# A change to a kernel

A Trainium2 kernel in Tile for eight cores. Each change is traced through the code before it is run; then its result is given, and at the end why.

## The inputs

From the reference program:

~~~python
D_MODEL = 2048
BATCH = 1
SEQ = 256
DEPTH = 1
MIX_WIDTH = D_MODEL
FOURIER_WIDTH = MIX_WIDTH // 2
N_FOURIER_GROUPS = 4
FOURIER_GROUP_DIM = FOURIER_WIDTH // N_FOURIER_GROUPS
ATTN_WIDTH = MIX_WIDTH - FOURIER_WIDTH
HEAD_DIM = 128
N_HEADS = ATTN_WIDTH // HEAD_DIM
WINDOW_DILATIONS = ((128, 1), (512, 4), (2048, 16))
D_FF = 4 * D_MODEL
IN_WIDTH = FOURIER_WIDTH + 3 * ATTN_WIDTH
RMS_EPS = 1e-6
kernel_name = "hybrid_fourier_dilated_alibi_block"
_drawn_inputs = setup_float32
def setup_float32(seed: int = 0) -> dict:
    key = jax.random.key(0)
    ks = jax.random.split(key, 10)
    f32 = jnp.float32
    x = jax.random.normal(ks[0], (BATCH, SEQ, D_MODEL), f32)
    norm_mix_g = 1.0 + 0.02 * jax.random.normal(ks[1], (DEPTH, D_MODEL), f32)
    w_in = jax.random.normal(ks[2], (DEPTH, D_MODEL, IN_WIDTH), f32) * D_MODEL ** -0.5
    w_fourier = jax.random.normal(ks[3], (DEPTH, N_FOURIER_GROUPS, FOURIER_GROUP_DIM, FOURIER_GROUP_DIM), f32) * FOURIER_GROUP_DIM ** -0.5
    w_out = jax.random.normal(ks[4], (DEPTH, MIX_WIDTH, D_MODEL), f32) * MIX_WIDTH ** -0.5
    norm_mlp_g = 1.0 + 0.02 * jax.random.normal(ks[5], (DEPTH, D_MODEL), f32)
    w_up = jax.random.normal(ks[6], (DEPTH, D_MODEL, D_FF), f32) * D_MODEL ** -0.5
    w_down = jax.random.normal(ks[7], (DEPTH, D_FF, D_MODEL), f32) * D_FF ** -0.5
    norm_final_g = 1.0 + 0.02 * jax.random.normal(ks[8], (D_MODEL,), f32)
    return {"x": x, "norm_mix_g": norm_mix_g, "w_in": w_in, "w_fourier": w_fourier,
            "w_out": w_out, "norm_mlp_g": norm_mlp_g, "w_up": w_up, "w_down": w_down,
            "norm_final_g": norm_final_g}
def setup_float32(seed=0):
    import zlib
    import numpy as np
    out = dict(_drawn_inputs(seed))
    spreads = {}
    factors = {'norm_mix_g': 4.899, 'norm_mlp_g': 3.251, 'norm_final_g': 2.863}
    for name, (base, spread) in spreads.items():
        noise = np.random.default_rng([zlib.crc32(name.encode()), seed]).standard_normal(out[name].shape)
        drawn = base * np.exp(spread * noise) if base else spread * noise
        out[name] = __import__('jax').numpy.asarray(drawn.astype(out[name].dtype))
    for name, factor in factors.items():
        out[name] = (out[name] * factor).astype(out[name].dtype)
    return out
def setup_inputs():
    return {k: jnp.asarray(v).astype(jnp.bfloat16) for k, v in setup_float32(0).items()}
~~~

## The kernel

This version passes the check below.

~~~python
import math
from contextlib import ExitStack
import ml_dtypes
import numpy as np
import concourse.bass as bass
from concourse import mybir
from concourse.kernels.custom_comms.mesh import tile_mesh_reducescatter_device
from concourse.libnrt import logical_to_physical_core_id, PhysicalAddress
from concourse.replica_groups import get_dma_mask_from_physical
F32 = mybir.dt.float32
BF16 = mybir.dt.bfloat16
ALU = mybir.AluOpType
ACTF = mybir.ActivationFunctionType
AX = mybir.AxisListType
ENG = mybir.EngineType
EPS = 1e-6
SEQ = 256
ACT_SET = 6
GROUPS = [list(range(8))]
def input_shard_spec():
    c8 = ("core_a", "core_b", "hbm")
    cols = ("hbm", "core_a", "core_b")
    return {
        "x": (None, None, "hbm"),
        "norm_mix_g": (None, "hbm"),
        "w_in": (None, "hbm", None),
        "w_fourier": (None, ("core_a", "core_b"), None, "hbm"),
        "w_out": (None, None, cols),
        "norm_mlp_g": (None, cols),
        "w_up": (None, None, c8),
        "w_down": (None, c8, None),
    }
def _tables():
    s = np.arange(SEQ)
    ang = 2.0 * np.pi * ((s[:, None] * s[None, :]) % SEQ) / SEQ
    cs = np.stack([np.cos(ang) / 16.0, np.sin(ang) / 16.0], axis=1)
    cs = cs[:128]
    dist = np.abs(s[:, None] - s[None, :])
    count = (dist <= 64).astype(np.float64) + (dist % 4 == 0) + (dist % 16 == 0)
    bias = np.empty((8, 128, 2, SEQ))
    for h in range(8):
        b = np.where(count > 0, (2.0 ** -(h + 1)) * dist, 1e30)
        bias[h] = b.reshape(2, 128, SEQ).transpose(1, 0, 2)
    count = count.reshape(2, 128, SEQ).transpose(1, 0, 2)
    bf = ml_dtypes.bfloat16
    return (
        np.ascontiguousarray(cs).astype(bf),
        np.ascontiguousarray(bias).astype(bf),
        np.ascontiguousarray(count).astype(np.uint8),
    )
def kernel(tc, ins, outs):
    nc = tc.nc
    with (
        tc.sbuf_pool(name="sb", bufs=1) as sb,
        tc.psum_pool(name="ps", bufs=1) as ps,
    ):
        _body(tc, nc, ins, outs[0], sb, ps)
def _body(tc, nc, ins, out, sb, ps):
    pe, act, dve, pool, sp = nc.tensor, nc.scalar, nc.vector, nc.gpsimd, nc.sync
    def T(shape, name, dtype=BF16):
        return sb.tile(shape, dtype, name=name)
    def P(bank, shape, dtype=F32):
        return ps.tile(shape, dtype, name=f"p{bank}", tag=f"bank{bank}")
    def after(dma, *insts):
        for i in insts:
            tc.add_manual_dep(
                dma.ins,
                i.ins.name,
                mybir.DependencyInfo(mybir.DependencyClass.Sync, mybir.DependencyReason.DATA),
                reason="load pacing",
            )
        return dma
    cs_d, bias_d, cnt_d = (
        nc.inline_tensor(t, name=n) for t, n in zip(_tables(), ("cs_tab", "bias_tab", "cnt_tab"))
    )
    x = T([128, 2, 1024], "x")
    xT = T([128, 8, SEQ], "xT")
    grow = T([32, 128], "grow")
    gT = T([128, 10], "gT", F32)
    ident = T([128, 128], "ident")
    ident32 = T([128, 128], "ident32", F32)
    ones = T([128, 128], "ones")
    ones32 = T([128, 128], "ones32", F32)
    wq, wk, wu_, wv = (T([128, 8, 256], n) for n in ("wq", "wk", "wu_", "wv"))
    bias = T([128, 2, SEQ], "bias")
    cnt = T([128, 2, SEQ], "cnt", mybir.dt.uint8)
    cs = T([128, 2, 2, SEQ], "cs")
    wf = T([128, 2, 128], "wf")
    wo = T([128, 16, 256], "wo")
    wup = T([128, 2, 4, 2, 1024], "wup")
    wdn = T([128, 4, 8, 512], "wdn")
    g3 = T([64, 512], "g3")
    ssp = T([128, 4], "ssp", F32)
    ssall = T([128, 8, 4], "ssall", F32)
    r_q = T([128, SEQ], "r_q", F32)
    r_k = T([128, SEQ], "r_k", F32)
    r_u = T([128, 2, SEQ], "r_u")
    r_v = T([128, 2, 128], "r_v")
    yf_all = T([128, 8, SEQ], "yf_all")
    ya_all = T([128, 8, SEQ], "ya_all")
    hg_all = [T([128, 8, SEQ], f"hg_all{i}") for i in range(2)]
    ss2_all = T([128, 8, 2], "ss2_all", F32)
    hsel = T([128, 2, 2048], "hsel")
    rs = [T([128, 512], f"rs{c}") for c in range(4)]
    dn0 = T([128, 2048], "dn0")
    f0 = T([64, 512], "f0")
    FIN = ((0, 256), (256, 512))
    fin = [[T([64, 8, b - a], f"fin{t}{a}") for a, b in FIN] for t in range(2)]
    shared1 = [ssall, r_q, r_k, r_u, r_v, yf_all, ya_all, *hg_all, ss2_all]
    shared2 = [*rs, *fin[0], *fin[1]]
    NAMES1 = ["ss", "q", "k", "u", "v", "yf0", "yf1", "ya0", "ya1", "h00", "h01", "h1", "ss2"]
    NAMES2 = ["rs0", "rs1", "rs2", "rs30", "rs31", "rs32", "f0", "f10", "f11", "f12", "f13"]
    S = {}
    def exchanges(names, shared):
        S.clear()
        S.update((n, i) for i, n in enumerate(names))
        return tc.collective(
            replica_groups=GROUPS, shared_outs=[t[:] for t in shared], sems=len(names)
        )
    with tc.manual_schedule(), ExitStack() as stack:
        cc = stack.enter_context(exchanges(NAMES1, shared1))
        def gather(name, dst, src, wait=True):
            inc = cc.remote_dma_broadcast_einops(
                dst, src, remote_sem=cc.sems[S[name]], repeat="R p f -> S p R f"
            )
            if wait:
                cc.wait_inc(cc.sems[S[name]], inc, acquire=[dst])
            return inc
        def a2a(name, dst, src, pattern):
            return cc.remote_dma_broadcast_einops(
                dst, src, remote_sem=cc.sems[S[name]], rearrange=pattern
            )
        chain = []
        def ld(out_, in_, *gates, depth=0):
            i = sp.dma_start(out=out_, in_=in_)
            g = list(gates)
            if depth and len(chain) >= depth:
                g.append(chain[-depth])
            after(i, *g)
            chain.append(i)
            return i
        act.add_instruction(
            mybir.InstLoadActFuncSet(act_func_set_id=ACT_SET, name=nc.get_next_instruction_name())
        )
        xv = ins["x"][0].rearrange("(t p) (h d) -> h p t d", p=128, h=2)
        sp.dma_start(out=x[:, :, 0:512], in_=xv[0])
        act.dma_start(out=x[:, :, 512:1024], in_=xv[1])
        act.dma_start(out=grow[0:8, :], in_=ins["norm_mix_g"].rearrange("o (k p) -> (o k) p", p=128))
        pid_s = sp.partition_id()
        pair_s = sp.snap(pid_s // 2)
        wi = ins["w_in"][0].rearrange("(k p) c -> p k c", p=128)
        wov = ins["w_out"][0].rearrange("(k p) c -> p k c", p=128)
        wupv = ins["w_up"][0].rearrange("(h q c p) f -> p c q h f", h=2, q=4, c=2, p=128)
        wdv = ins["w_down"][0].rearrange("(k p) (c n) -> p c k n", p=128, c=4)
        def load_w(tile, base, *gates, k=slice(0, 8), **kw):
            return ld(tile[:, k, :], wi[:, k, bass.ds(pair_s * 256 + base, 256)], *gates, **kw)
        def load_wo(q, *gates, **kw):
            ld(wo[:, q * 4:q * 4 + 4, :], wov[:, q * 4:q * 4 + 4, :], *gates, **kw)
        def load_up(c, q, h, *gates, **kw):
            ld(wup[:, c, q, h, :], wupv[:, c, q, h, :], *gates, **kw)
        KH = (slice(0, 4), slice(4, 8))
        for kh in KH:
            load_w(wq, 1024, k=kh)
        g3r = T([4, 512], "g3r")
        grow2 = T([2, 128], "grow2")
        sp.dma_start(out=grow2[:], in_=ins["norm_mlp_g"].rearrange("o (k p) -> (o k) p", p=128))
        sp.dma_start(out=g3r[:], in_=ins["norm_final_g"].rearrange("(c f) -> c f", c=4))
        warm = T([128, 512], "warm")
        dve.memset(warm[:], 0.0)
        def fill(bank, n, cols=512):
            p = P(bank, [128, 512])
            for _ in range(n):
                pe.matmul(p[:, 0:cols], lhsT=warm[:, 0:128], rhs=warm[:, 0:cols], start=True, stop=True)
        fill(7, 5)
        pool.memset(ones32[:], 1.0)
        epst = T([128, 1], "epst", F32)
        dve.memset(epst[:], EPS)
        dve.memset(ones[:], 1.0)
        pid_v = dve.partition_id()
        par_v = dve.snap(pid_v % 2)
        oth_v = dve.snap((pid_v + 1) % 2)
        quart_v = dve.snap(pid_v // 2)
        pool.affine_select(
            out=ident32[:], in_=ones32[:], pattern=[[-1, 128]], compare_op=ALU.is_equal,
            fill=0.0, base=0, channel_multiplier=1,
        )
        dve.tensor_copy(ident[:], ident32[:])
        sel = T([128, 68], "sel")
        dve.memset(sel[:], 0.0)
        e16 = T([128, 16], "e16", F32)
        dve.tensor_reduce(e16[:], ident32[:].rearrange("p (r a) -> p a r", a=16), AX.X, ALU.add)
        dve.tensor_copy(sel[:].rearrange("p (a c) -> p a c", c=4)[:, 0:16, 3], e16[:])
        b16 = T([64, 16], "b16", F32)
        dve.tensor_reduce(b16[:], ident32[0:64, 0:64].rearrange("p (a c) -> p a c", c=4), AX.X, ALU.add)
        e4 = T([4, 16, 4], "e4")
        dve.tensor_copy(e4[:], ident[0:4, 0:4].rearrange("p (o c) -> p o c", o=1).to_broadcast([4, 16, 4]))
        gsum = T([64, 16, 4], "gsum", F32)
        dve.tensor_copy(gsum[:], b16[:].rearrange("p (a o) -> p a o", o=1).to_broadcast([64, 16, 4]))
        def inv_sqrt(dst, ssum):
            n = dst.shape[0]
            act.activation(dst[:], ssum[:], ACTF.Ln, scale=1.0 / 2048.0, bias=epst[0:n, :])
            act.activation(dst[:], dst[:], ACTF.Exp, scale=-0.5)
        scr = T([128, 1024], "scr")
        scr2 = T([128, 1024], "scr2")
        def sq_act(t, h):
            act.activation(
                scr[:, 0:512], x[:, t, h * 512:(h + 1) * 512], ACTF.Square,
                accum_out=ssp[:, 2 * h + t:2 * h + t + 1],
            )
        gps = P(6, [128, 16], BF16)
        xps = [P(0, [128, 4, SEQ], BF16), P(1, [128, 2, SEQ], BF16), P(2, [128, 2, SEQ], BF16)]
        xps_k = [xps[0][:, k, :] for k in range(4)] + [xps[1 + k // 2][:, k % 2, :] for k in range(4)]
        def xtrans(k):
            for t in range(2):
                pe.transpose(
                    xps_k[k][:, t * 128:(t + 1) * 128], x[:, t, k * 128:(k + 1) * 128], ident[:]
                )
        def xt_dve(k):
            return dve.tensor_scalar(xT[:, k, :], xps_k[k], gT[:, k:k + 1], None, ALU.mult)
        for k in range(4):
            xtrans(k)
        g_tr = pe.transpose(gps[:, 0:8], grow[0:8, :], ident[0:8, 0:8])
        for k in range(4, 8):
            xtrans(k)
        def sq_dve(t, h):
            return dve.scalar_tensor_tensor(
                scr2[:, 0:512], x[:, t, h * 512:(h + 1) * 512], 1.0, x[:, t, h * 512:(h + 1) * 512],
                ALU.mult, ALU.mult, accum_out=ssp[:, 2 * h + t:2 * h + t + 1],
            )
        for h in range(2):
            sq_act(0, h)
            sq_ev = sq_dve(1, h)
        gather("ss", ssall[:], ssp[:])
        dve.tensor_copy(gT[:, 0:8], gps[:, 0:8])
        for k in range(4):
            xt_dve(k)
        for k in range(4, 8):
            act.activation(xT[:, k, :], xps_k[k], ACTF.Copy, scale=gT[:, k:k + 1])
        load_w(wk, 2048, g_tr, k=KH[0])
        load_w(wk, 2048, k=KH[1])
        for kh in KH:
            load_w(wu_, 0, k=kh, depth=4)
        ld(wf[:], ins["w_fourier"][0, 0].rearrange("(k p) e -> p k e", p=128), depth=4)
        ld(cs[:, 0], cs_d[:], depth=4)
        ld(bias[:], bias_d[bass.ds(pid_s, 1)].rearrange("o p t k -> (o p) t k"), depth=4)
        sst = T([128, 4], "sst", F32)
        dve.tensor_tensor(sst[:], ssall[:, 0, :], ssall[:, 1, :], ALU.add)
        dve.tensor_tensor(sst[:, 0:2], sst[:, 0:2], sst[:, 2:4], ALU.add)
        inv = T([128, 2], "inv", F32)
        inv_sqrt(inv, sst[:, 0:2])
        dinv = T([128, 2, 128], "dinv", F32)
        dve.tensor_scalar(dinv[:, 0, :], ident32[:], inv[:, 0:1], None, ALU.mult)
        act.activation(dinv[:, 1, :], ident32[:], ACTF.Copy, scale=inv[:, 1:2])
        xres = T([128, 2, 256], "xres")
        dve.tensor_copy(xres[:], x[:, :, bass.ds(quart_v * 256, 256)])
        KO = (0, 1, 2, 3, 4, 5, 6, 7)
        def proj_j(p, w, j, ks=KO):
            for k in ks:
                i = pe.matmul(
                    p[:, j, :], lhsT=w[:, k, j * 128:(j + 1) * 128], rhs=xT[:, k, :],
                    start=(k == 0), stop=(k == 7),
                )
            return i
        def send(*items):
            for arm in tc.SwitchCoreId([ENG.Pool], n=128):
                base = arm.logical - arm.logical % 8
                rank = arm.logical % 8
                peer = logical_to_physical_core_id(base + (rank ^ 1))
                pa = PhysicalAddress.from_phys(peer)
                mask = get_dma_mask_from_physical(arm.pa.phys, peer)
                for name, dst, src in items:
                    cc.remote_dma(
                        dst[:], src(1 - rank % 2), remote_sem=cc.sems[S[name]],
                        pid=pa.pnc, routing_id=pa.rid, dma_engine_mask=mask,
                    )
            for name, dst, _ in items:
                cc.wait_inc(cc.sems[S[name]], 16, acquire=[dst[:]])
        q_ps = P(3, [128, 2, SEQ])
        for k in (0, 4, 1, 2, 5, 3, 6, 7):
            for j in range(2):
                pe.matmul(
                    q_ps[:, j, :], lhsT=wq[:, k, j * 128:(j + 1) * 128], rhs=xT[:, k, :],
                    start=(k == 0 and j == 0), stop=(k == 7 and j == 1),
                )
        for sgn in range(2):
            act.activation(
                cs[:, 1].rearrange("p n (k a) -> p n k a", a=2)[:, :, :, sgn],
                cs[:, 0].rearrange("p n (k a) -> p n k a", a=2)[:, :, :, sgn],
                ACTF.Copy, scale=1.0 - 2.0 * sgn,
            )
        k_ps = P(2, [128, 2, SEQ])
        proj_j(k_ps, wk, 0, KO[:4])
        ips = P(6, [128, SEQ])
        pe.matmul(
            ips[:], lhsT=ones32[:], rhs=dinv[:].rearrange("p t c -> p (t c)"), start=True, stop=True
        )
        invb = T([128, 1, SEQ], "invb", F32)
        dve.tensor_copy(invb[:, 0, :], ips[:])
        q_own, q_snd, k_own, k_snd = (T([128, 1, SEQ], n, F32) for n in ("q_own", "q_snd", "k_own", "k_snd"))
        qs = -(128.0 ** -0.5)
        dve.scalar_tensor_tensor(q_snd[:], q_ps[:, bass.ds(oth_v, 1), :], qs, invb[:], ALU.mult, ALU.mult)
        dve.scalar_tensor_tensor(q_own[:], q_ps[:, bass.ds(par_v, 1), :], qs, invb[:], ALU.mult, ALU.mult)
        proj_j(k_ps, wk, 0, KO[4:])
        k_mm = proj_j(k_ps, wk, 1)
        load_w(wv, 3072, k=slice(0, 2), depth=4)
        load_w(wv, 3072, k_mm, k=slice(2, 4))
        k_ev = dve.tensor_tensor(k_snd[:], k_ps[:, bass.ds(oth_v, 1), :], invb[:], ALU.mult)
        dve.tensor_tensor(k_own[:], k_ps[:, bass.ds(par_v, 1), :], invb[:], ALU.mult)
        load_w(wv, 3072, k=KH[1])
        ld(cnt[:], cnt_d[:])
        load_wo(0)
        u_ps = P(4, [128, 2, SEQ])
        um = T([128, 2, SEQ], "um")
        for j in range(2):
            proj_j(u_ps, wu_, j)
        um_ev = act.activation(um[:], u_ps[:], ACTF.Copy)
        load_wo(1, um_ev)
        load_wo(2)
        load_wo(3)
        send(("q", r_q, lambda o: q_snd[:, 0, :]), ("k", r_k, lambda o: k_snd[:, 0, :]))
        qT = T([128, SEQ], "qT", F32)
        kT = T([128, SEQ], "kT", F32)
        dve.tensor_tensor(qT[:], q_own[:, 0, :], r_q[:], ALU.add)
        dve.tensor_tensor(kT[:], k_own[:, 0, :], r_k[:], ALU.add)
        s_ps = [P(t, [128, SEQ]) for t in range(2)]
        def soft_exp(t):
            act.activation(p_[:, t, :], s_sb[:, t, :], ACTF.Exp, scale=-1.0, bias=nm[:, t:t + 1])
        nm = T([128, 2], "nm", F32)
        den = T([128, 2], "den", F32)
        s_sb = T([128, 2, SEQ], "s_sb", F32)
        p_ = T([128, 2, SEQ], "p_")
        pm = T([128, 2, SEQ], "pm")
        pn = T([128, 2, SEQ], "pn")
        for t in range(2):
            pe.matmul(s_ps[t][:], lhsT=qT[:, t * 128:(t + 1) * 128], rhs=kT[:], start=True, stop=True)
            dve.tensor_tensor_reduce(
                s_sb[:, t, :], s_ps[t][:], bias[:, t, :], 1.0, 3.0e38, ALU.add, ALU.min, nm[:, t:t + 1]
            )
            if t == 0:
                soft_exp(t)
        send(("u", r_u, lambda o: um[:]))
        uT = T([128, 2, SEQ], "uT")
        uT_ev = dve.tensor_tensor(uT[:], um[:], r_u[:], ALU.add)
        ab_ps = P(5, [128, 2, 256])
        for m in range(2):
            for n in range(2):
                for k in range(2):
                    pe.matmul(
                        ab_ps[:, m, n * 128:(n + 1) * 128], lhsT=cs[:, k, n, m * 128:(m + 1) * 128],
                        rhs=wf[:, k, :], start=(k == 0), stop=(k == 1),
                    )
        ab = T([128, 2, 256], "ab")
        act.activation(ab[:, :, 0:128], ab_ps[:, :, 0:128], ACTF.Copy)
        act.activation(ab[:, :, 128:256], ab_ps[:, :, 128:256], ACTF.Copy, scale=-1.0)
        soft_exp(1)
        for t in range(2):
            dve.scalar_tensor_tensor(
                pm[:, t, :], p_[:, t, :], 1.0, cnt[:, t, :], ALU.mult, ALU.mult,
                accum_out=den[:, t:t + 1],
            )
            dve.reciprocal(den[:, t:t + 1], den[:, t:t + 1])
            dve.tensor_scalar(pn[:, t, :], pm[:, t, :], den[:, t:t + 1], None, ALU.mult)
        v_snd = T([128, 2, 128], "v_snd")
        v = T([128, 2, 128], "v")
        v_ps = [P(7, [128, 256]), P(3, [128, 256])]
        def values(t):
            for k in range(8):
                pe.matmul(
                    v_ps[t][:], lhsT=xT[:, k, t * 128:(t + 1) * 128], rhs=wv[:, k, :],
                    start=(k == 0), stop=(k == 7),
                )
            return dve.tensor_scalar(
                v_snd[:, t, :], v_ps[t][:, bass.ds(oth_v * 128, 128)], inv[:, t:t + 1], None, ALU.mult
            )
        load_up(0, 0, 0, uT_ev)
        values(0)
        pq_ps = P(2, [128, 2, 256])
        pq = T([128, 2, 256], "pq")
        for t in range(2):
            for m in range(2):
                pe.matmul(
                    pq_ps[:, t, :], lhsT=uT[:, m, t * 128:(t + 1) * 128], rhs=ab[:, m, :],
                    start=(m == 0), stop=(m == 1),
                )
        for t in range(2):
            act.activation(pq[:, t, :], pq_ps[:, t, :], ACTF.Copy, scale=inv[:, t:t + 1])
        values(1)
        send(("v", r_v, lambda o: v_snd[:]))
        TOK = (slice(0, 128), slice(128, 256))
        yf_ps = P(0, [128, SEQ])
        for t in range(2):
            for n in range(2):
                i = pe.matmul(
                    yf_ps[:], lhsT=pq[:, t, n * 128:(n + 1) * 128], rhs=cs[:, t, n, :],
                    start=(t == 0 and n == 0), stop=(t == 1 and n == 1),
                )
                yf_mm = i if t + n == 0 else yf_mm
        ld(wup[:, 0, 0, 1, 0:512], wupv[:, 0, 0, 1, 0:512], yf_mm)
        yf = T([128, SEQ], "yf")
        act.activation(yf[:], yf_ps[:], ACTF.Copy)
        for t in range(2):
            gather(f"yf{t}", yf_all[:, :, TOK[t]], yf[:, TOK[t]])
        pt_ps = [P(1, [128, 2, 128], BF16), P(2, [128, 2, 128], BF16)]
        o_ps = [P(0, [128, 128]), P(2, [128, 128])]
        pT = [T([128, 2, 128], f"pT{t}") for t in range(2)]
        ya = T([128, SEQ], "ya")
        for t in range(2):
            for kt in range(2):
                pe.transpose(pt_ps[t][:, kt, :], pn[:, t, kt * 128:(kt + 1) * 128], ident[:])
        dve.tensor_copy(pT[0][:], pt_ps[0][:])
        act.activation(pT[1][:], pt_ps[1][:], ACTF.Copy)
        for t in range(2):
            dve.scalar_tensor_tensor(
                v[:, t, :], v_ps[t][:, bass.ds(par_v * 128, 128)], inv[:, t:t + 1], r_v[:, t, :],
                ALU.mult, ALU.add,
            )
        h_ps = [[P(4, [128, 128])[:], P(5, [128, 128])[:]]]
        h1 = P(6, [128, SEQ])
        h_ps.append([h1[:, TOK[0]], h1[:, TOK[1]]])
        for c in range(2):
            for t in range(2):
                pe.matmul(
                    h_ps[c][t], lhsT=xres[:, t, c * 128:(c + 1) * 128], rhs=ident[:],
                    start=(c == 0 or t == 0), stop=False,
                )
        for t in range(2):
            for kt in range(2):
                pe.matmul(o_ps[t][:], lhsT=v[:, kt, :], rhs=pT[t][:, kt, :], start=(kt == 0), stop=(kt == 1))
            ya_ev = dve.tensor_copy(ya[:, TOK[t]], o_ps[t][:])
            gather(f"ya{t}", ya_all[:, :, TOK[t]], ya[:, TOK[t]])
        g2_ps = P(1, [128, 2], BF16)
        pe.transpose(g2_ps[:], grow2[:], ident[0:2, 0:2])
        dve.tensor_copy(gT[:, 8:10], g2_ps[:])
        g3_ps = P(7, [64, 512])
        pe.matmul(g3_ps[:], lhsT=e4[:].rearrange("p a c -> p (a c)"), rhs=g3r[:], start=True, stop=True)
        act.activation(g3[:], g3_ps[:], ACTF.Copy)
        ld(wup[:, 0, 0, 1, 512:1024], wupv[:, 0, 0, 1, 512:1024], ya_ev)
        load_up(0, 1, 0)
        def wo_part(out_, c, part, cols=slice(0, SEQ), last=False):
            src = ya_all if part else yf_all
            for r in range(8):
                pe.matmul(
                    out_, lhsT=wo[:, part * 8 + r, c * 128:(c + 1) * 128], rhs=src[:, r, cols],
                    start=False, stop=(last and r == 7),
                )
        hg = [T([128, SEQ], f"hg{c}") for c in range(2)]
        hb = [T([128, SEQ], f"hb{c}") for c in range(2)]
        hsq = [T([128, SEQ], f"hsq{c}") for c in range(2)]
        def h0_out(t):
            wo_part(h_ps[0][t], 0, 1, TOK[t], True)
            ev = dve.tensor_scalar(hg[0][:, TOK[t]], h_ps[0][t], gT[:, 8:9], None, ALU.mult)
            gather(f"h0{t}", hg_all[0][:, :, TOK[t]], hg[0][:, TOK[t]])
            act.activation(hsq[0][:, TOK[t]], h_ps[0][t], ACTF.Square)
            act.activation(hb[0][:, TOK[t]], h_ps[0][t], ACTF.Copy)
            return ev
        wo_part(h_ps[0][0], 0, 0, TOK[0])
        wo_part(h_ps[1][0], 1, 0, TOK[0])
        wo_part(h_ps[0][1], 0, 0, TOK[1])
        h0_out(0)
        hg0_ev = h0_out(1)
        load_up(0, 1, 1, hg0_ev)
        load_up(0, 2, 0)
        load_up(0, 2, 1)
        wo_part(h_ps[1][1], 1, 0, TOK[1])
        wo_part(h1[:], 1, 1, last=True)
        hg_ev = dve.tensor_scalar(hg[1][:], h1[:], gT[:, 9:10], None, ALU.mult)
        gather("h1", hg_all[1][:], hg[1][:])
        act.activation(hsq[1][:], h1[:], ACTF.Square)
        act.activation(hb[1][:], h1[:], ACTF.Copy)
        a_ps = [P(b, [128, 2, SEQ]) for b in (0, 1, 2, 3)]
        aT = T([128, 8, SEQ], "aT")
        def up(c, q, h, f, cols=slice(0, SEQ), start=False):
            pe.matmul(
                a_ps[f // 2][:, f % 2, cols], lhsT=wup[:, c, q, h, f * 128:(f + 1) * 128],
                rhs=hg_all[c][:, q * 2 + h, cols], start=start and f % 2 == 0,
                stop=(c == 1 and q == 3 and h == 1 and f % 2 == 1),
            )
        for t in range(2):
            for h in range(2):
                for f in range(8):
                    up(0, 0, h, f, TOK[t], t == 0 and h == 0)
        load_up(0, 3, 0, hg_ev)
        for c in range(2):
            for q in range(3 - 3 * c, 4):
                for h in range(2):
                    if (c, q, h) != (0, 3, 0):
                        load_up(c, q, h, depth=5)
        for c in range(4):
            for hh in range(2):
                ld(wdn[:, c, hh * 4:hh * 4 + 4, :], wdv[:, c, hh * 4:hh * 4 + 4, :], depth=3)
        for q in range(1, 4):
            for h in range(2):
                for f in range(8):
                    up(0, q, h, f)
        ht_ps = P(7, [128, 2, SEQ], BF16)
        for t in range(2):
            for c in range(2):
                pe.transpose(
                    ht_ps[:, t, c * 128:(c + 1) * 128], hb[c][:, t * 128:(t + 1) * 128], ident[:]
                )
        for t in range(2):
            dve.memset(hsel[:, t, :], 0.0)
        dve.tensor_copy(hsel[:, :, bass.ds(par_v * 1024 + quart_v * 256, 256)], ht_ps[:])
        s2_ps = P(4, [128, 2])
        for t in range(2):
            for c in range(2):
                pe.matmul(
                    s2_ps[:, t:t + 1], lhsT=hsq[c][:, t * 128:(t + 1) * 128], rhs=ones[:, 0:1],
                    start=(c == 0), stop=(c == 1),
                )
        s2 = T([128, 2], "s2", F32)
        act.activation(s2[:], s2_ps[:], ACTF.Copy)
        gather("ss2", ss2_all[:], s2[:])
        for q in range(2):
            for h in range(2):
                for f in range(8):
                    up(1, q, h, f)
        arb = [T([128, 2, SEQ], f"ar{i}", F32) for i in range(2)]
        for p2 in range(4):
            for q in range(2, 4):
                for h in range(2):
                    for f in (2 * p2, 2 * p2 + 1):
                        up(1, q, h, f)
            ap = a_ps[p2][:]
            ar = arb[p2 % 2]
            act.activation(ar[:], ap, ACTF.Relu)
            dve.tensor_tensor(aT[:, 2 * p2:2 * p2 + 2, :], ap, ar[:], ALU.mult)
        sc2 = T([128, 2], "sc2", F32)
        dve.tensor_reduce(sc2[:], ss2_all[:].rearrange("p r t -> p t r"), AX.X, ALU.add)
        dve.tensor_scalar(sc2[:], sc2[:], 1.0 / 2048.0, EPS, ALU.mult, ALU.add)
        rs2 = T([128, 2], "rs2", F32)
        dve.reciprocal(rs2[:], sc2[:])
        banks = [4, 5, 6, 7]
        def down(p, t, c, ks, cols=slice(0, 512)):
            for k in ks:
                pe.matmul(
                    p[:], lhsT=aT[:, k, t * 128:(t + 1) * 128], rhs=wdn[:, c, k, cols],
                    start=(k == 0), stop=(k == 7),
                )
        dn_late = []
        def down_out(p, t, c, name=None, cols=slice(0, 512)):
            a, b = cols.start, cols.stop
            d = dn0[:, c * 512 + a:c * 512 + b] if t == 0 else T([128, b - a], f"dn{c}{a}")[:]
            i = dve.scalar_tensor_tensor(
                d, p[:], rs2[:, t:t + 1], hsel[:, t, c * 512 + a:c * 512 + b], ALU.mult, ALU.add
            )
            if t == 1 and c == 0:
                dn_late.append(d)
            elif t == 1:
                inc = a2a(name, rs[c][:, cols], d, "R (S a) f -> S (R a) f")
                cc.wait_inc(cc.sems[S[name]], inc, acquire=[rs[c][:, cols]])
            return i
        BASE = (0, 384, 512)
        f_ps = [P(1, [64, 384]), P(2, [64, 128])]
        def fin_add(c, banks_=(0, 1)):
            for bk in banks_:
                pe.matmul(
                    f_ps[bk][:], lhsT=sel[:, 3 - c:67 - c], rhs=rs[c][:, BASE[bk]:BASE[bk + 1]],
                    start=(c == 0), stop=(c == 3),
                )
        fss_t = [T([64, 2], f"fss{t}", F32) for t in range(2)]
        fg = s_sb[0:64].rearrange("p t k -> p (t k)")
        fsq = T([64, 512], "fsq")
        def fin_square(t, bk):
            a, b = (0, 512) if t == 0 else BASE[bk:bk + 2]
            f = f0[:] if t == 0 else f_ps[bk][:]
            act.activation(fsq[:, a:b], f, ACTF.Square, accum_out=fss_t[t][:, bk:bk + 1])
            if t == 1:
                dve.tensor_tensor(fg[:, a:b], f, g3[:, a:b], ALU.mult)
        def fin_norm(t):
            g_ps = P(3, [64, 1])
            n = t + 1
            for h in range(n):
                pe.matmul(
                    g_ps[:], lhsT=gsum[:].rearrange("p a c -> p (a c)"), rhs=fss_t[t][:, h:h + 1],
                    start=(h == 0), stop=(h == n - 1),
                )
            fi = T([64, 1], f"fi{t}", F32)
            inv_sqrt(fi, g_ps)
            return fi
        def fin_out(t, fi):
            inc = 0
            for i, (a, b) in enumerate(FIN):
                fo = T([64, b - a], f"fo{t}{a}")
                if t == 0:
                    dve.scalar_tensor_tensor(
                        fo[:], f0[:, a:b], fi[:, 0:1], g3[:, a:b], ALU.mult, ALU.mult
                    )
                    inc += gather("f0", fin[0][i][:], fo[:], wait=False)
                else:
                    dve.tensor_scalar(fo[:], fg[:, a:b], fi[:, 0:1], None, ALU.mult)
                    for j in range(2):
                        r = slice(j * 32, j * 32 + 32)
                        gather(f"f1{2 * i + j}", fin[1][i][r], fo[r])
            if t == 0:
                cc.wait_inc(cc.sems[S["f0"]], inc, acquire=[f[:] for f in fin[0]])
        def fin_store(eng, t, i, r0=0, r1=64):
            a, b = FIN[i]
            return eng.dma_start(
                out=out[0, t * 128:(t + 1) * 128, :].rearrange(
                    "(r a) (c f) -> (a c) r f", a=16, c=4
                )[r0:r1, :, a:b],
                in_=fin[t][i][r0:r1],
            )
        n_down = [0]
        def down_bank():
            n_down[0] += 1
            return banks[(n_down[0] - 1) % 4]
        def down_full(t, c, mid=None):
            p = P(down_bank(), [128, 512])
            down(p, t, c, range(4))
            if mid:
                mid()
            down(p, t, c, range(4, 8))
            return down_out(p, t, c, f"rs{c}")
        down_full(0, 0)
        down_full(1, 0)
        down_full(0, 1)
        down_full(0, 2)
        down_full(0, 3)
        stack.close()
        tile_mesh_reducescatter_device(
            tc, f0[:], dn0[:], "R (S a) (c f) -> S (a c) f", sizes={"f": 512}, replica_groups=GROUPS
        )
        cc = stack.enter_context(exchanges(NAMES2, shared2))
        inc = a2a("rs0", rs[0][:], dn_late[0], "R (S a) f -> S (R a) f")
        cc.wait_inc(cc.sems[S["rs0"]], inc, acquire=[rs[0][:]])
        down_full(1, 1)
        down_full(1, 2)
        for i, (a, b) in enumerate(((0, 256), (256, 384), (384, 512))):
            p = P(down_bank(), [128, b - a])
            down(p, 1, 3, range(8), slice(a, b))
            down_out(p, 1, 3, f"rs3{i}", slice(a, b))
        fin_square(0, 0)
        fin_out(0, fin_norm(0))
        fin_store(sp, 0, 0)
        fin_store(act, 0, 1)
        for c in range(3):
            fin_add(c)
        for bk in range(2):
            fin_add(3, (bk,))
            fin_square(1, bk)
        fin_out(1, fin_norm(1))
        for j in range(4):
            fin_store(act if j % 2 else sp, 1, j // 2, j % 2 * 32, j % 2 * 32 + 32)
~~~

## The check

Each version is built for the chip and then run in the instruction-level simulator with its race detector on. The run must end, and the outputs must be finite and agree with the reference within bounds. A version can fail by a data race, a semaphore race, a deadlock, NaN or inf, wrong values, a read of memory that it has not written, or a refusal by the build. The simulator fills memory that was never written with NaN and refuses most reads of bytes that still belong to an earlier tile. Tile gives a tile its slot at its first write; tiles of one tag take their slots in the order in which the code first writes them, while other ready work may be reordered; a deadlock over slots is found when the kernel is built.

## Change 1, to the kernel above

~~~diff
--- before.py
+++ after.py
@@ -4,7 +4,6 @@
 import numpy as np
 import concourse.bass as bass
 from concourse import mybir
-from concourse.kernels.custom_comms.mesh import tile_mesh_reducescatter_device
 from concourse.libnrt import logical_to_physical_core_id, PhysicalAddress
 from concourse.replica_groups import get_dma_mask_from_physical
 F32 = mybir.dt.float32
@@ -101,21 +100,23 @@
     hg_all = [T([128, 8, SEQ], f"hg_all{i}") for i in range(2)]
     ss2_all = T([128, 8, 2], "ss2_all", F32)
     hsel = T([128, 2, 2048], "hsel")
-    rs = [T([128, 512], f"rs{c}") for c in range(4)]
+    rs = [T([128, 512], f"part{c}") for c in range(4)]
     dn0 = T([128, 2048], "dn0")
     f0 = T([64, 512], "f0")
     FIN = ((0, 256), (256, 512))
     fin = [[T([64, 8, b - a], f"fin{t}{a}") for a, b in FIN] for t in range(2)]
-    shared1 = [ssall, r_q, r_k, r_u, r_v, yf_all, ya_all, *hg_all, ss2_all]
-    shared2 = [*rs, *fin[0], *fin[1]]
-    NAMES1 = ["ss", "q", "k", "u", "v", "yf0", "yf1", "ya0", "ya1", "h00", "h01", "h1", "ss2"]
-    NAMES2 = ["rs0", "rs1", "rs2", "rs30", "rs31", "rs32", "f0", "f10", "f11", "f12", "f13"]
+    shared1 = [ssall, r_q, r_k, r_u, r_v, yf_all, ya_all, *hg_all]
+    rdy_all = T([128, 8, 2], "rdy_all")
+    shared2 = [ss2_all, rdy_all, f0, *rs, *fin[0], *fin[1]]
+    NAMES1 = ["ss", "q", "k", "u", "v", "yf0", "yf1", "ya0", "ya1", "h00", "h01", "h1"]
+    NAMES2 = ["ss2", "rdy", "half0", "rs0", "rs1", "rs2", "rs30", "rs31", "rs32", "f0", "f10", "f11", "f12", "f13"]
     S = {}
-    def exchanges(names, shared):
+    def exchanges(names, shared, sources=()):
         S.clear()
         S.update((n, i) for i, n in enumerate(names))
         return tc.collective(
-            replica_groups=GROUPS, shared_outs=[t[:] for t in shared], sems=len(names)
+            replica_groups=GROUPS, shared_outs=[t[:] for t in shared],
+            shared_ins=[t[:] for t in sources], sems=len(names),
         )
     with tc.manual_schedule(), ExitStack() as stack:
         cc = stack.enter_context(exchanges(NAMES1, shared1))
@@ -467,6 +468,8 @@
         gather("h1", hg_all[1][:], hg[1][:])
         act.activation(hsq[1][:], h1[:], ACTF.Square)
         act.activation(hb[1][:], h1[:], ACTF.Copy)
+        stack.close()
+        cc = stack.enter_context(exchanges(NAMES2, shared2, [dn0]))
         a_ps = [P(b, [128, 2, SEQ]) for b in (0, 1, 2, 3)]
         aT = T([128, 8, SEQ], "aT")
         def up(c, q, h, f, cols=slice(0, SEQ), start=False):
@@ -537,16 +540,13 @@
                     p[:], lhsT=aT[:, k, t * 128:(t + 1) * 128], rhs=wdn[:, c, k, cols],
                     start=(k == 0), stop=(k == 7),
                 )
-        dn_late = []
         def down_out(p, t, c, name=None, cols=slice(0, 512)):
             a, b = cols.start, cols.stop
             d = dn0[:, c * 512 + a:c * 512 + b] if t == 0 else T([128, b - a], f"dn{c}{a}")[:]
             i = dve.scalar_tensor_tensor(
                 d, p[:], rs2[:, t:t + 1], hsel[:, t, c * 512 + a:c * 512 + b], ALU.mult, ALU.add
             )
-            if t == 1 and c == 0:
-                dn_late.append(d)
-            elif t == 1:
+            if t == 1:
                 inc = a2a(name, rs[c][:, cols], d, "R (S a) f -> S (R a) f")
                 cc.wait_inc(cc.sems[S[name]], inc, acquire=[rs[c][:, cols]])
             return i
@@ -618,13 +618,13 @@
         down_full(0, 1)
         down_full(0, 2)
         down_full(0, 3)
-        stack.close()
-        tile_mesh_reducescatter_device(
-            tc, f0[:], dn0[:], "R (S a) (c f) -> S (a c) f", sizes={"f": 512}, replica_groups=GROUPS
+        inc = gather("rdy", rdy_all[:], dn0[:, 2046:2048], wait=False)
+        cc.wait_inc(cc.sems[S["rdy"]], inc, acquire=[rdy_all[:]], block_collective=True)
+        inc = cc.remote_dma_broadcast_einops(
+            f0[:], dn0[:], remote_sem=cc.sems[S["half0"]], reduce="R (S a) (c f) -> S (a c) f",
+            op=ALU.add, sizes={"f": 512},
         )
-        cc = stack.enter_context(exchanges(NAMES2, shared2))
-        inc = a2a("rs0", rs[0][:], dn_late[0], "R (S a) f -> S (R a) f")
-        cc.wait_inc(cc.sems[S["rs0"]], inc, acquire=[rs[0][:]])
+        cc.wait_inc(cc.sems[S["half0"]], inc, acquire=[f0[:]], acquire_for_writing=[dn0[:]])
         down_full(1, 1)
         down_full(1, 2)
         for i, (a, b) in enumerate(((0, 256), (256, 384), (384, 512))):
~~~

### Trace

Step 1. The hunks, in order.
- Import: `tile_mesh_reducescatter_device` goes.
- Tiles: the four `rs` tiles are named `part0` to `part3`. `ss2_all` moves from `shared1` to `shared2`; `rdy_all` [128, 8, 2] bf16 is new; `f0` joins `shared2`.
- Names: `NAMES1` falls from 13 to 12 and `NAMES2` grows from 11 to 14, adding `ss2`, `rdy`, `half0`. `exchanges` gains `sources`, passed as `shared_ins`.
- After the `h1` gather: the first collective closes and the second opens with `[dn0]`.
- `down_out`: `dn_late` goes, and every t == 1 block sends at once.
- Before `down_full(1, 1)`: close, helper, reopen and late `rs0` send are replaced by a `rdy` gather with a blocking wait and a reducing remote DMA from `dn0` into `f0` on `half0`.

Step 2. Is every semaphore name looked up in the collective that owns it? `S.clear()` runs at the second `exchanges`. Names used before it are ss, q, k, u, v, yf0, yf1, ya0, ya1, h00, h01, h1: 12, all in `NAMES1`. Afterwards come ss2, rs0, rdy, half0, rs1, rs2, rs30, rs31, rs32, f0, f10 to f13: 14, all in `NAMES2`, indices 0 to 13. `gather`, `a2a` and `down_out` read `cc` and `S` when called. `gather` and `a2a` close over the variable `cc` of `_body`, and the new assignment `cc = stack.enter_context(...)` rebinds that same variable. The lookups agree.

Step 3. Does closing early leave a transfer of the first collective unaccounted? Each first-collective gather uses `wait=True`, and `send` has `cc.wait_inc(cc.sems[S[name]], 16, ...)`. The last, `h1`, is waited on by `cc.wait_inc(..., acquire=[dst])` before `stack.close()`. `hg_all` is still read later by `up`, but locally, and nothing in the second collective writes it. Back-to-back collectives also stood in the old text. How the exit recycles semaphores is left out of the printed lines.

Step 4. Can a peer write into second-collective memory before it is free here? `ss2_all`, `rdy_all`, `f0`, the `rs` tiles and the four `fin` tiles have no earlier writer or reader. `ss2_all` is first written by `gather("ss2", ...)`, after the second opening, and read by `dve.tensor_reduce(sc2[:], ss2_all[:]...)` after its acquire. Each element of its 8 ranks by 2 tokens is written. Nothing stale is met here.

Step 5. Tags. `rs2 = T([128, 2], "rs2", F32)` carries the name that the third `rs` tile used to carry. Were a slot shared by name, opening the second collective before `rs2` is first written would put a long-lived receive buffer in front of it. The line `T([128, 512], f"part{c}")` removes that question: no other tile is called part0 to part3. `rdy_all` is unique too. `dn00`, now sent at once, differs from `dn0`.

Step 6. Space: `rdy_all` takes 8·2·2 = 32 bytes per partition, and a separated `rs2` at most another 32. The printed tiles come to roughly 202 KiB of about 208, and the growth is under 100 bytes. The margin exceeds 5 KiB.

Step 7. The early `rs0`. `down_full(1, 0)` passes `f"rs{c}"` = "rs0". DVE writes `dn00` [128, 512], then `a2a("rs0", rs[0][:, 0:512], d, ...)` reads it and the wait acquires `rs[0]`. The first reader of `rs[0]` is `fin_add(0)`, much later. `rs1` and `rs2` follow the same route; the third block splits at 0, 256, 384, 512 over rs30, rs31 and rs32, each with its own semaphore. No two of these transfers share a count.

Step 8. The riskiest access: the reducing DMA reads `dn0` of all eight cores. What shows that a peer's 2048 columns are written? `rdy` sends `dn0[:, 2046:2048]`, which overlaps only the t = 0, c = 3 block, columns 1536 to 2047. The DMA's direct dependency is therefore on the last of four DVE writes. The others, at c = 0, 1, 2, precede it on the same DVE queue. The Trainium skill, on PSUM, states that the VectorE queue is strict FIFO, and its VectorE page says that the next op does not start until the pipe empties, though it warns that this is no data-visibility fence for a same-engine read.

Step 9. That warning needs care: does the completion of write c = 3 cover c = 0? Between them stand the `dn00`, c = 1 and c = 2 instructions, each streaming 512 elements. The consumer waits on the semaphore of c = 3 and is not a next DVE op reading without a wait. In-order completion on one queue makes that count cover the earlier ones. The c = 2 write directly before it is covered by the same count. So a peer's `rdy` increment implies that all its `dn0` columns are done.

Step 10. Does the wait gate the reduction? `cc.wait_inc(cc.sems[S["rdy"]], inc, acquire=[rdy_all[:]], block_collective=True)` waits for the full count from the gather. Nothing reads `rdy_all`, so the acquire alone would not order the reduction; `block_collective=True` holds the later collective instructions, and the `half0` DMA is the next one. The builder's code behind the flag is not printed. By its name and place it closes the gap.

Step 11. Deadlock? Each core issues its `rdy` before waiting for the others, and producing `dn0` depends on `ss2`, whose gather comes earlier on every core. `rs0` is also issued before the block. `rs1` waits behind it but no `rdy` depends on `rs1`. There is no cycle.

Step 12. The reduction's shape and value: `dn0` is [128, 2048], with R = 8 cores, S·a = 128 giving a = 16, c = 4 and f = 512. The output is (a c) = 64 by 512, matching `f0`. The old helper got the same pattern, sizes and tensors, so row a·4+c still matches `gsum`, `g3` and `fin_store`. Dtypes are bf16 on both sides, so there is no cast. `ALU.add` in the DMA datapath is legal by the DMA page's collective-compute row.

Step 13. After it, `acquire=[f0[:]]` precedes `fin_square(0, 0)` and the `f0` reads in `fin_out`. `dn0` is not written again. The name "f0" is a separate semaphore from "half0". Does a peer still read `dn0` when a core ends? No later write touches it, and peers owe `f0` to every core before the kernel can finish.

Step 14. Weighing: no certain fault was found. The riskiest new access is the remote read of `dn0`, closed by the `rdy` wait with `block_collective=True`. What remains is a possible race finding if the flag orders less than its name says, or a builder check on a direct reduction. The forecast is a pass.

Verdict before the run: it passes the check (chance of passing: 77 in 100).

### Result

The version passed the check.

## Why change 1 passed

A near version deadlocked:

~~~text
concourse.bass_interp.DeadlockException: Deadlock detected!
Tile rs2_1237 (needed by I-1238, InstReciprocal from kernel.py::535) is waiting for a slot of tag 'rs2' (without tag= or offset=, a tile's tag is its name) of pool 'sb' (bufs=1); all of that tag's slots are held by rs2_134.
Tile p4_1287 (needed by I-1288, InstMatmult from kernel.py::539) is waiting for a slot of tag 'bank4' of pool 'ps' (bufs=1); all of that tag's slots are held by p4_1244.
If the tiles on a line above must be live at the same time, raise bufs= for their tag or give some of them another tag.
[cut]
~~~

From that version to this one:

~~~diff
--- before.py
+++ after.py
@@ -101,5 +101,5 @@
     ss2_all = T([128, 8, 2], "ss2_all", F32)
     hsel = T([128, 2, 2048], "hsel")
-    rs = [T([128, 512], f"rs{c}") for c in range(4)]
+    rs = [T([128, 512], f"part{c}") for c in range(4)]
     dn0 = T([128, 2048], "dn0")
     f0 = T([64, 512], "f0")
~~~

The place where it could most easily have broken is a tile's name. In the near version the third tile of `rs` is "rs2", the same name as `rs2 = T([128, 2], "rs2", F32)`. The message gives the rule: without `tag=` or `offset=` a tile's tag is its name, and the pool has `bufs=1`.

The second collective now opens before the up projection, so `rs2_134`, which must be the receive buffer since the code has only two tiles of that name, holds the slot first. `rs2_1237` waits for it at the `InstReciprocal`, which is `dve.reciprocal(rs2[:], sc2[:])`. The buffer is last read by `fin_add(2)`, whose data come from `down_out`, which needs that reciprocal: a cycle. `p4_1287` is the consequence: bank 4 is not freed while `down_out` is stuck.

`f"part{c}"` removes the clash. The kernel before the change had it too, but there the reciprocal came before the second collective opened, and the DVE writes of `down_out`, the last readers of that small tile, did not depend on that collective, so no cycle closed.

The other risk is the pull of peers' `dn0`. `rdy` sends columns 2046 to 2047, which the last of the four DVE writes fills, and `block_collective=True` makes Pool wait for all cores before the reduce is issued.

The trace in hindsight. The forecast was right. Step 5 met the decisive point: it named the shared "rs2" name, the receive buffer in front, and the line that closes it. Steps 8 to 10 closed the read of the peers' `dn0`. Step 3 is false in one point: `cc.wait_inc` there only declares the count of `h1` and waits for nothing before `stack.close()`; the later reads of `hg_all` by `up` wait for it. The space sum in step 6 recounts to about 201.5 KiB before padding, which agrees with its figure. Step 10 rested on the name of `block_collective`; the flag does make the call a Pool wait that holds this collective's later sends. Step 3 left the recycling of semaphores unseen, and step 14 left open a builder check on the direct reduction; the pass settles both for this build and simulator run. A run on the chip: not run.

To carry over. When a collective is opened earlier, check every receive buffer's tile name against later tiles of the same pool: with `bufs=1` and without `tag=` or `offset=` a shared name is a shared slot, and a buffer that now comes first can block a value its own data depend on.
